# A change to a kernel

A Trainium2 kernel in raw Bass. Each change is traced through the code before it is run; then its result is given, and at the end why.

## The inputs

From the reference program:

~~~python
D_MODEL = 1024
BATCH = 1
SEQ = 512
DEPTH = 2
GRID_W = 64
CTX_LEN = 256
HEAD_DIM = 64
ROPE_THETA = 10000.0
Q_BLOCK = 128
MLA_HEADS = 8
MLA_Q_RANK = 256
MLA_KV_RANK = 128
MLA_NOPE = 64
MLA_ROPE = 32
MLA_V = 64
SWA_HEADS = 8
SWA_KV_HEADS = 2
SWA_GROUP = SWA_HEADS // SWA_KV_HEADS
WINDOW = 128
DIFF_HEADS = D_MODEL // (2 * HEAD_DIM)
D_FF = 2816
ALPHA = (2 * DEPTH) ** 0.25
BETA = (8 * DEPTH) ** -0.25
LN_EPS = 1e-5
RMS_EPS = 1e-6
NEG_INF = -1e30
N_EVEN = (DEPTH + 1) // 2
N_ODD = DEPTH // 2
EVEN_Q_SIZES = (MLA_Q_RANK, SWA_HEADS * HEAD_DIM)
EVEN_KV_SIZES = (MLA_KV_RANK, MLA_ROPE, SWA_KV_HEADS * HEAD_DIM, SWA_KV_HEADS * HEAD_DIM)
EVEN_Q_COLS = sum(EVEN_Q_SIZES)
EVEN_IN = EVEN_Q_COLS + sum(EVEN_KV_SIZES)
EVEN_OUT = MLA_HEADS * MLA_V + SWA_HEADS * HEAD_DIM
DIFF_QK_COLS = DIFF_HEADS * 2 * HEAD_DIM
ODD_IN = 3 * DIFF_QK_COLS
ODD_OUT = DIFF_HEADS * 2 * HEAD_DIM
DEPTH_2 = 1
SSM_WIDTH = D_MODEL // 2
SSM_GROUP = 16
SSM_STATE = 64
DT_MIN = 1e-3
def setup_inputs(seed=0):
    out = dict(first_inputs(seed))
    for name, value in second_inputs(seed + 1).items():
        if name != "x":
            out[name + "_2"] = value
    return out
def setup_inputs(seed=0):
    import zlib
    import numpy as np
    out = dict(_drawn_inputs(seed))
    spreads = {}
    factors = {'b_mod': 7.227,
     'ln1_g': 2.992,
     'ln1_b': 2.835,
     'ln2_g': 3.077,
     'ffn_conv_b': 8.0,
     'mla_q_norm': 8.0,
     'mla_w_qb': 5.814,
     'mla_kv_norm': 8.0,
     'swa_sink': 31.842,
     'diff_lam_q1': 8.0,
     'diff_lam_k1': 5.751,
     'diff_lam_q2': 38.0,
     'diff_lam_k2': 64.0,
     'diff_subln_g': 64.0,
     'mix_norm_g_2': 2.919,
     'ssm_lam_re_2': 200.0,
     'q_norm_g_2': 29.467,
     'k_norm_g_2': 30.691,
     'cmp_pe_2': 12.269,
     'ffn_norm_g_2': 13.573,
     'ln2_b': 4.091,
     'ssm_lam_im_2': 42.776,
     'ssm_b_re_2': 57.928,
     'ssm_b_im_2': 57.464,
     'ssm_c_re_2': 57.408,
     'ssm_c_im_2': 57.296,
     'ssm_log_dt_2': 44.368}
    for name, (base, spread) in spreads.items():
        noise = np.random.default_rng([zlib.crc32(name.encode()), seed]).standard_normal(out[name].shape)
        drawn = base * np.exp(spread * noise) if base else spread * noise
        out[name] = jnp.asarray(drawn.astype(out[name].dtype))
    for name, factor in factors.items():
        out[name] = (out[name] * factor).astype(out[name].dtype)
    return out
~~~

## The kernel

This version passes the check below. Parts that the changes do not touch are left out, as marked.

~~~python
import math
from contextlib import ExitStack
import numpy as np
import concourse.bass as bass
from concourse import mybir
F32 = mybir.dt.float32
F32R = mybir.dt.float32r
I32 = mybir.dt.int32
ALU = mybir.AluOpType
ACT = mybir.ActivationFunctionType
AX_X = mybir.AxisListType.X
P = 128
D = 1024
KD = D // P
S, L = 512, 256
T = S + L
# ... lines 17 to 19 left out
HD = 64
MLA_H, NOPE, ROPE = 8, 64, 32
MLA_D = NOPE + ROPE
SWA_H, KV_H = 8, 2
DIFF_H = 8
# ... lines 25 to 28 left out
SSM_G, SSM_P, SSM_W = 32, 64, 16
SSM_T = SSM_G * SSM_P // P
CMP_BLOCK = 32
# ... lines 32 to 37 stand in the diff
HALF = 12
PLAIN = ("mod", "w_qb", "w_kvb", "cmp1", "cmp2")
PS_RING = 4
ALL = ((0, S, 0), (S, L, 1))
# ... lines 42 to 58 left out
def mod1_chunks(half, m, down=False):
    if down:
        step = HALF - 1 + m if half == 0 else None
    else:
        step = m - 1 if half == 0 else m - 1 + KD
# ... lines 64 to 73 left out
HEAD_OF = [p + 4 * t for p in range(4) for t in range(2)]
STEP = 4
CHUNKS = S // STEP
TURNED_AT = {14: (3, 2), 15: (1,), 17: (0,)}
EARLY = 2 * KD
def mod_steps():
    steps, given = [], {0: EARLY, 1: 0}
    def step(where, layer, n):
# ... lines 82 to 89 stand in the diff
        for down, tiles_ in ((False, ms), (True, range(KD if half == 0 else 0))):
            for m in tiles_:
                if mod1_chunks(half, m, down):
                    step(("ffn", half, down, m), 1, len(mod1_chunks(half, m, down)))
    step(("ffn", 1, True, 0), 1, 0)
# ... lines 95 to 102 stand in the diff
    for key in IN2:
        w += [("in2",) + key] + [chunk for at, chunk in CMP_AT if at == key]
    for m in range(KD):
        w += [("mg", m, b) for b in range(3)] + [("glu", m), ("ycy", m)]
    w += [("mix2", m) for m in range(KD)] + ff_chunks(2)
    return w
def chunk_floats(key):
    if key[0] == "down" and key[4] == 1:
# ... lines 111 to 116 stand in the diff
          ("lam", 4 * HD), ("subln", 1), ("mix_g", 8), ("ffn_g", 8), ("lam_re", 16), ("lam_im", 16),
          ("log_dt", 16), ("ssm_d", 4), ("conv2", 12), ("qn", 1), ("kn", 3), ("pe", 32), ("sel", 2)]
CONSTS = [("ident", 128), ("rot64", 128), ("rot32", 32), ("cos64", S), ("sin64", S),
          ("before", 128), ("after", 128), ("ones", 1), ("cmp_mask", 64),
          ("head_rows", 8), ("m1024", 128), ("m64", 128)]
def columns(table):
    at, out = 0, {}
# ... lines 124 to 129 left out
def build(nc, io, known):
# ... lines 131 to 133 left out
    s_index = {k: n for n, k in enumerate(splits)}
    msteps = mod_steps()
    m_index = {where: n for n, (where, _, _) in enumerate(msteps)}
    with ExitStack() as ctx:
        def sb(name, shape, dt=F32):
            return ctx.enter_context(nc.sbuf_tensor(name, shape, dt))
        X = sb("X", [P, KD, T])
# ... lines 141 to 144 left out
        Y = sb("Y", [P, Y_N])
        HS = nc.alloc_sbuf_tensor_at("HS", [P, H_N], F32R, offset=h_at)
# ... lines 147 to 160 left out
        PS = [PSA[:, i, :] for i in range(PS_RING)] + [PSF[:, 3584:4096], PSF[:, 3072:3584],
                                                       PSF[:, 512:1024], PSF[:, 1536:2048],
                                                       PSF[:, 2560:3072]]
        PAIR_T = PSF[:, 2048:3584]
        def const(name, rows=slice(0, P)):
            a, n = C_AT[name]
            return C[rows, a:a + n]
        def par(name, lo=0, n=None, rows=slice(0, P)):
            a, m = P_AT[name]
            return PR[rows, a + lo:a + lo + (m - lo if n is None else n)]
# ... lines 171 to 182 left out
        weights_split = sem("weights_split")
# ... lines 184 to 189 left out
        rope32_landed = sem("rope32_landed")
# ... lines 191 to 211 left out
        low_rank_normed = sem("low_rank_normed")
        low_rank_squared = sem("low_rank_squared")
# ... lines 214 to 225 left out
        rope_done = sem("rope_done")
# ... lines 227 to 237 left out
        psum_filled = [sem(f"psum_filled{i}") for i in range(len(PS))]
        psum_drained = [sem(f"psum_drained{i}") for i in range(len(PS))]
# ... lines 240 to 242 left out
        def one(name, key=None):
            given[name] = given.get(name, 0) + 1
            known[name, key] = given[name]
            return 1
        def value(name, key=None):
            return known.get((name, key), 1)
        def take(key, at=None):
            if at is None:
                given["jobs"] = given.get("jobs", -1) + 1
                at = given["jobs"] % PS_RING
            given["slot", at] = given.get(("slot", at), 0) + 1
            known["job", key] = (at, given["slot", at])
        def slot(key):
            return known.get(("job", key), (0, 1))[0]
        def turn(key):
            return known.get(("job", key), (0, 1))[1]
# ... lines 259 to 262 left out
        def w_last_job(key, *chunk):
            known["chunk", w_index[chunk]] = ("job", key)
# ... lines 265 to 284 left out
        def part(buf, at, *dims):
            n = int(np.prod(dims))
            v = buf[:, at:at + n]
            if len(dims) == 1:
                return v
            names = "abcd"[:len(dims)]
            return v.rearrange(f"p ({' '.join(names)}) -> p {' '.join(names)}",
                               **dict(zip(names, dims)))
        HT2 = part(HS, 0, 2, KD, T)
# ... lines 294 to 301 stand in the diff
        PTSWA = part(Y, 16 * T, 2, 2 * T)
        QA = part(Y, 20 * T, 2, T)
        KVA = part(Y, 22 * T, T)
        KR = part(Y, 23 * T, T)
# ... lines 306 to 316 left out
        MEANS = {T: part(Y, 16896, P), S: HTMP[:, 0, S:S + P]}
        ROOTS = {T: part(Y, 17024, P), S: HTMP[:, 0, S + P:T]}
        ROOTS2, MIX_SUM = HTMP[:, 1, S:S + P], HTMP[:, 1, S + P:T]
        SQUARES = {"ln1_0": (part(Y, 10240, KD, S), part(Y, 8192, KD, L)),
# ... lines 321 to 325 left out
        for m, at, rest in ((4, 0, 7680), (5, 2048, 8192), (6, 4096, 8704), (7, 10240, 17664)):
# ... lines 327 to 333 left out
        for chunk, buf, at in ((("up", 0, 1), YS, 12288), (("gate", 0, 2), YS, 14336),
                               (("diff_in", 3), YS, 10240), (("diff_in", 4), YS, 12288),
                               (("up", 1, 1), HS, 8192), (("gate", 1, 2), HS, 10240),
                               (("in2", "u", 3), YS, 0), (("in2", "cb", 0), YS, 2048),
                               (("up", 2, 1), YS, 16384), (("gate", 2, 2), YS, 12288)):
# ... lines 339 to 384 left out
        BP = {3: BB, 2: part(H32, 8192, 2, SSM_T, 32), 1: part(H32, 9216, 2, SSM_T, 32)}
# ... lines 386 to 389 left out
        NP = [part(Y, at, 1024) for at in (8192, 9216, 10240, 14848)]
# ... lines 391 to 449 left out
        HOME_FREE = {"ln1_0": lambda k: 0, "ln2_0": lambda k: 6 if k > 2 else 4, "ln1_1": lambda k: 4,
                     "ln2_1": lambda k: 5 if k > 3 else 4, "ffn_norm": lambda k: 5 if k > 3 else 4}
        REST_FREE = {"ln2_0": lambda k: KD - 1, "ln2_1": lambda k: 7 if k > 3 else 6,
                     "ffn_norm": lambda k: 7 if k > 3 else 6}
        block = ctx.enter_context(nc.Block())
        SWA_UNITS = [("swa", p, i) for p in range(SWA_H // 2) for i in range(6)]
        MLA_UNITS = [("mla", p, i) for p in range(MLA_H // 2) for i in range(6)]
# ... lines 457 to 463 stand in the diff
        def key_tiles(u):
            kind, h, i = u
# ... lines 466 to 501 left out
        def _(sp):
# ... lines 503 to 514 left out
            for c in range(3, len(wplan)):
                if c == W_RING:
                    sp.dma_start(C[:], io["consts"]).then_inc(consts_landed, 16)
                if c >= W_RING:
                    before = wplan[c - W_RING]
                    if before in s_index:
                        sp.wait_ge(weights_split, s_index[before] + 1)
# ... lines 522 to 529 left out
        def _(pe):
# ... lines 531 to 541 left out
            def parts(chunk, cols=P):
                home = split_home(s_index[chunk])
                k = chunk_floats(chunk) // cols
                return home[:, :, 0:k * cols].rearrange("p a (k c) -> p a k c", c=cols)
            def products(out, w, x, first, last):
                mm(out, w[0], x[0], first, False)
                mm(out, w[0], x[1], False, False)
                return mm(out, w[1], x[0], False, last)
            def tile(key, chunk, src, rngs, K=KD, k0=0, release=True, at=None, between=None):
                pe.wait_ge(weights_split, s_index[chunk] + 1)
                w = parts(chunk)
                take(key, at)
                if turn(key) > 1:
                    pe.wait_ge(psum_drained[slot(key)], turn(key) - 1)
                ps = PS[slot(key)]
                for k in range(K):
                    for lo, n, _ in rngs:
                        ins = products(ps[:, lo:lo + n], (w[:, 0, k0 + k], w[:, 1, k0 + k]),
                                       (src[:, 0, k, lo:lo + n], src[:, 1, k, lo:lo + n]),
                                       k == 0, k == K - 1)
                    if k == K - 1:
                        ins.then_inc(psum_filled[slot(key)], 1)
                    if between:
# ... lines 565 to 584 stand in the diff
                    ins = mm(out[g:g + 32, :], silu_c[:, k, :], w[:, k, :], k < 4, k >= 4)
                return ins
            def early_products(q):
                key = ("early", q, "products")
# ... lines 589 to 594 left out
            def early_sums(q):
# ... lines 596 to 599 left out
                pe.wait_ge(psum_drained[slot(("early", q, "products"))], turn(("early", q, "products")))
# ... lines 601 to 603 left out
            def mod_matmuls(n, ps):
                sums, products = mod_columns(n)
# ... lines 606 to 625 left out
            def first_tiles(jobs, name, src, rngs, between=None):
                ws = []
                for key, chunk in jobs:
                    pe.wait_ge(weights_split, s_index[chunk] + 1)
# ... lines 630 to 645 left out
            def mean(key, name, tiles, rngs, ready=None):
                def rhs(k, lo, n):
                    return tiles(k)[:, lo:lo + n]
                take(key)
                if turn(key) > 1:
                    pe.wait_ge(psum_drained[slot(key)], turn(key) - 1)
                ps = PS[slot(key)]
                K = ready[1]
                for k in range(K):
                    ready[0](k)
                    for lo, n, _ in rngs:
                        ins = mm(ps[:, lo:lo + n], const(name), rhs(k, lo, n), k == 0, k == K - 1)
                ins.then_inc(psum_filled[slot(key)], 1)
            def first_tiles_of(jobs, name, src, rngs, between, last=1):
# ... lines 660 to 663 left out
                for r, (lo, n, _) in enumerate(rngs):
                    for k in range(KD):
                        pe.wait_ge(input_ready, value("input_ready", (name, r, k)))
                        for (key, chunk), w in zip(jobs, ws):
                            if r == k == 0:
                                pe.wait_ge(weights_split, s_index[chunk] + 1)
# ... lines 670 to 687 left out
            def column_sums(key, what, r, ks):
                lo, n, _ = norm_ranges(key)[r]
                q = n // 4
                for k in ks:
                    if k == 0:
                        fixed((key, what, r), 5)
                    if what == "mean":
                        tile_ = made_by(key, r, k)
                        pe.wait_ge(psum_drained[slot(tile_)], turn(tile_))
                        src = X[:, k, lo:lo + n]
                    else:
                        pe.wait_ge(squared, value("squared", (key, r, k)))
                        src = SQUARES[key][r][:, k, :]
# ... lines 701 to 712 left out
            def spread(key, what, r):
# ... lines 714 to 716 left out
                if what == "mean":
                    pe.wait_ge(psum_drained[5], turn((key, "mean", r)))
# ... lines 719 to 764 left out
            def rotate(key, src, name="rot64", rows=slice(0, P)):
                take((key, "rot"))
                if turn((key, "rot")) > 1:
                    pe.wait_ge(psum_drained[slot((key, "rot"))], turn((key, "rot")) - 1)
                ps = PS[slot((key, "rot"))]
                mm(ps[rows, 0:S], const(name, rows), src, True, True).then_inc(psum_filled[slot((key, "rot"))], 1)
            def pair_attention(units, score, values):
# ... lines 772 to 785 left out
                def transposes(u, n):
# ... lines 787 to 791 left out
                    for t in range(2):
                        pe.wait_ge(psum_drained[slot((u, "scores", t))], turn((u, "scores", t)))
                        rows = pair_rows(u, n, t)
# ... lines 795 to 798 left out
                def output(u, n):
# ... lines 800 to 806 left out
                    tiles = key_tiles(u)
# ... lines 808 to 833 left out
            def down_tile(key, chunks, ms, rngs, n, wait=False, release=True, at=None, between=None):
# ... lines 835 to 837 left out
                for c, chunk in enumerate(chunks):
                    pe.wait_ge(weights_split, s_index[chunk] + 1)
# ... lines 840 to 899 left out
            def early_modulation(k):
                if k % 2 == 0 and k < 6:
                    early_sums(k // 2 + 1)
                elif k % 2 and k < 5:
                    early_products(k // 2 + 2)
            first_tiles([(key, ("even_in", n)) for n, key in enumerate(EVEN_JOBS[:3])], "even", HT2, ALL,
                        early_modulation)
# ... lines 907 to 942 stand in the diff
            wq = [W[:, w_slot("w_qb", k), 0:768] for k in range(2)]
            for h in range(MLA_H):
                project(("qm", h), lambda k: wq[k][:, h * MLA_D:(h + 1) * MLA_D], 2,
# ... lines 946 to 951 stand in the diff
            for h in range(MLA_H):
                project(("km", h), lambda k: w[:, h * HD:(h + 1) * HD], 1,
                        lambda k, lo, n: KVA[:, lo:lo + n], ALL, slice(0, HD))
                pe.wait_ge(psum_drained[slot(("qm", h))], turn(("qm", h)))
                rotate(("qm", h), QM[64:96, h, 0:S], "rot32", slice(64, 96))
# ... lines 957 to 964 left out
            pe.wait_ge(rope_done, value("rope_done", ("qm", MLA_H - 1)))
# ... lines 966 to 972 left out
            def mix0_tile(m, r, between):
                tile(("mix0", r, m), ("mix0", m), HT2, ALL[r:r + 1], release=r == 1 and m < 3, at=m % 3,
                     between=between)
# ... lines 976 to 1012 left out
            for g in range(2):
                for c in range(4):
                    chunk = ("diff_in", 16 + 4 * g + c)
                    pe.wait_ge(weights_split, s_index[chunk] + 1)
                    w = parts(chunk, S)
                    for t in range(6):
# ... lines 1019 to 1029 left out
                        if g and c == 3 and t in (3, 4):
                            if t == 3:
                                for what in ("dq", "dk"):
                                    pe.wait_ge(rope_done, value("rope_done", (what, 7)))
# ... lines 1034 to 1414 left out
        def _(act):
            def link(ins):
                n = steps["act_step"] = steps["act_step"] + 1
                ins.then_inc(act_step, 1)
                act.wait_ge(act_step, n)
            def copy_out(key, dst, rows=slice(0, P), lo=0, n=T, scale=1.0, func=ACT.Copy):
                act.wait_ge(psum_filled[slot(key)], turn(key))
                ps = PS[slot(key)]
                act.activation(dst, ps[rows, lo:lo + n], func, scale=scale).then_inc(psum_drained[slot(key)], 1)
            def root(key, dst, n, which, scale=1.0, rows=slice(0, P)):
                act.wait_ge(psum_filled[slot(key)], turn(key))
                ps = PS[slot(key)]
                act.activation(dst, ps[rows, 0:n], ACT.Sqrt, bias=eps[rows, which:which + 1],
                               scale=scale).then_inc(psum_drained[slot(key)], 1)
# ... lines 1429 to 1437 left out
            def more_weights(chunk):
                for n in parts_due(steps["rounded"], chunk):
                    round_weights(n)
# ... lines 1441 to 1446 left out
            def norm_of(key):
# ... lines 1448 to 1532 left out
                for k in range(KD + 1):
# ... lines 1534 to 1538 left out
                    if k in EXTRA_AT[key]:
                        last = made_by(key, 1, KD - 1)
                        act.wait_ge(psum_filled[slot(last)], turn(last))
# ... lines 1542 to 1556 left out
            def pair_attention(units):
                for n in range(len(units) + 1):
                    if n < len(units):
                        u = units[n]
                        w = len(key_tiles(u)) * P + (u[0] == "swa")
                        top, sums, _ = pair_stat(n)
                        for t in range(2):
                            key = (u, "scores", t)
                            act.wait_ge(row_max, value("row_max", (u, t)))
                            if u[0] == "mla" and 2 * n + t >= 3:
                                m = n - 2 + t
                                act.wait_ge(psum_filled[slot((units[m], "turned"))], turn((units[m], "turned")))
                            act.activation(pair_rows(u, n, t)[:, 0:w], PS[slot(key)][:, 0:w], ACT.Exp,
                                           bias=top[:, t:t + 1], accum_out=sums[:, t:t + 1])\
                                .then_inc(psum_drained[slot(key)], 1)
                    if n >= 1:
                        u = units[n - 1]
                        w = len(key_tiles(u)) * P
                        if n >= 3:
                            turned_read(act, units[n - 3])
                        act.wait_ge(psum_filled[slot((u, "turned"))], turn((u, "turned")))
                        act.activation(pair_turned(u, n - 1)[:, 0:2 * w], PAIR_T[:, 0:2 * w], ACT.Copy)\
                            .then_inc(psum_drained[slot((u, "turned"))], 1)
            def feed_forward(f, n):
                for half, ms in halves():
# ... lines 1582 to 1585 left out
                    for m in ms:
# ... lines 1587 to 1591 left out
                        if f < 2:
                            act.activation(gc, ps[:, 0:n], ACT.Identity,
                                           scale=par("conv_w", f * 66 + 22 + m, 1),
                                           bias=par("conv_b", f * 22 + m, 1)).then_inc(gate_begun, one("gate_begun", (f, m)))
# ... lines 1596 to 1632 left out
            act.wait_ge(input_ready, value("input_ready", ("even", KD - 1)))
            act.dma_start(Y[:, 25 * T:25 * T + 2 * S], io["rope32"]).then_inc(rope32_landed, 16)
            for n, key in enumerate(EVEN_JOBS):
                what, m = key[0], key[-1]
                if what == "qa":
                    act.wait_ge(psum_filled[slot(key)], turn(key))
                    act.activation(SQ[:, m, :], PS[slot(key)][:, 0:T], ACT.Square).then_inc(low_rank_squared, one("low_rank_squared", m))
                    copy_out(key, QA[:, m, :])
                elif what == "qs":
                    copy_out(key, QS[:, m, :], scale=HD ** -0.5)
                elif what == "kva":
# ... lines 1644 to 1664 stand in the diff
                copy_out(("km", h), KM[0:HD, h, :], slice(0, HD))
            for m in range(6):
                copy_out(("vm", m), VM[:, m, :], n=512)
            more_weights(("w_kvb",))
            pair_attention(MLA_UNITS)
# ... lines 1670 to 1681 left out
            def keep_values(g, j):
                key = ("dv", g, j)
                act.wait_ge(psum_filled[slot(key)], turn(key))
                act.activation(VD[:, 2 * j:2 * j + 2, g * S:(g + 1) * S],
                               PS[slot(key)][:].rearrange("p (t c) -> p t c", t=2),
                               ACT.Copy).then_inc(psum_drained[slot(key)], 1)
# ... lines 1688 to 1724 left out
            last = ("head_sum", DIFF_H - 1)
            act.wait_ge(psum_drained[slot(last)], turn(last))
            act.activation(stat[:, 96:128], stat[:, 96:128], ACT.Sqrt, scale=1.0 / P)\
                .then_inc(head_rooted, one("head_rooted"))
            for h in range(DIFF_H):
                act.wait_ge(psum_drained[slot(("head_inverse", h))], turn(("head_inverse", h)))
                act.activation(HS2[:, 0, h, :], OD[:, h, :], ACT.Copy).then_inc(input_rounded, one("input_rounded", ("head", h)))
# ... lines 1732 to 1757 left out
            def keep_kernels():
# ... lines 1759 to 1761 left out
                for r in range(4):
                    rows = slice(32 * r, 32 * r + 32)
# ... lines 1764 to 1778 left out
            def hidden_values():
                key = ("hidden", 1)
                act.wait_ge(psum_filled[slot(key)], turn(key))
                for m in range(2):
                    src = PS[slot(key)][:, 32 * m:32 * m + 32].rearrange("p (g c) -> p g c", g=2)
# ... lines 1784 to 1873 left out
        def _(pool):
            def link(ins):
                n = steps["pool_step"] = steps["pool_step"] + 1
                ins.then_inc(pool_step, 1)
                pool.wait_ge(pool_step, n)
# ... lines 1879 to 1894 left out
            pool.memset(eps[:, 1:2], RMS_EPS).then_inc(constants_set, one("constants_set"))
            pool.wait_ge(condition_ready, value("condition_ready"))
# ... lines 1897 to 1902 stand in the diff
            scale_normed("diff", "mix1", S)
            scale_normed(1, ("down", 1), S)
# ... lines 1905 to 1917 left out
            last = ("down", 1, 0, KD - 1)
            pool.wait_ge(b_bar, value("b_bar", 0))
            pool.wait_ge(psum_filled[slot(last)], turn(last))
# ... lines 1921 to 1923 left out
        def _(dve):
            def link(ins):
                n = steps["dve_step"] = steps["dve_step"] + 1
                ins.then_inc(dve_step, 1)
                dve.wait_ge(dve_step, n)
            tt, ts, stt = dve.tensor_tensor, dve.tensor_scalar, dve.scalar_tensor_tensor
# ... lines 1930 to 1937 left out
            def modulation(where):
                n = m_index[where]
                key, now = ("mods", n), msteps[n][2]
                sums, products = mod_columns(n)
# ... lines 1942 to 1954 left out
            def split_weights(n):
# ... lines 1956 to 1958 left out
                tt(home[:, 1, 0:f], W[:, c % W_RING, 0:f], home[:, 0, 0:f].bitcast(F32), ALU.subtract)\
                    .then_inc(weights_split, 1)
                steps["split"] = n + 1
            def more_weights(chunk):
                for n in parts_due(steps["split"], chunk):
                    split_weights(n)
# ... lines 1965 to 1982 left out
            def rope(key, dst, rows=slice(0, P), tab="64", tmp=None):
                tmp = ROT[:, 0:S] if tmp is None else tmp
                cos, sin = ((const("cos64", rows), const("sin64", rows)) if tab == "64"
                            else (ROPE32[rows, 0, :], ROPE32[rows, 1, :]))
                dve.wait_ge(psum_filled[slot((key, "rot"))], turn((key, "rot")))
                ps = PS[slot((key, "rot"))]
                tt(tmp[rows], ps[rows, 0:S], sin, ALU.mult).then_inc(psum_drained[slot((key, "rot"))], 1)
                link(tt(dst, dst, cos, ALU.mult))
                tt(dst, dst, tmp[rows], ALU.add).then_inc(rope_done, one("rope_done", key))
                dve.wait_ge(rope_done, value("rope_done", key))
# ... lines 1993 to 2019 left out
            def norm_of(key, gate, after=None):
# ... lines 2021 to 2045 left out
                def centre(r, ks):
                    lo, n, _ = ranges[r]
                    dve.wait_ge(psum_filled[spread_at(r)], turn((key, "spread", "mean", r)))
# ... lines 2049 to 2054 left out
                def inverse(r):
                    q = ranges[r][1] // 4
                    root = ROOTS[n_all][:, 0:q]
                    dve.wait_ge(psum_drained[5], turn((key, "var", r)))
                    dve.reciprocal(root, root).then_inc(inverted, one("inverted", (key, r)))
# ... lines 2060 to 2065 left out
                    stt(total, PS[8][:, q:2 * q], 2.0, total, ALU.mult, ALU.add).then_inc(psum_drained[8], 1)
                    dve.wait_ge(psum_drained[8], turn((key, "mix", r)))
                    tt(total, total, root, ALU.mult).then_inc(mix_sums, one("mix_sums", r))
# ... lines 2069 to 2101 left out
                def rest(r, k):
                    lo, n, _ = ranges[r]
                    if r == 0 and key in REST_FREE:
                        last = made_by(key, 1, REST_FREE[key](k))
                        dve.wait_ge(psum_filled[slot(last)], turn(last))
# ... lines 2107 to 2156 left out
                        centre(1, (2 * k - 12, 2 * k - 11))
                normalise(0, during)
                if not EXTRA_AT[key]:
# ... lines 2160 to 2166 stand in the diff
                    tile_, at = first_tile + u[1], slice((u[2] - 1) * P, (u[2] + 1) * P)
                    plain, hi, lo = HT32[:, 1, tile_, at], HT2[:, 0, tile_, at], HT2[:, 1, tile_, at]
                    ps = PS[slot(key)]
# ... lines 2170 to 2174 left out
                for n in range(len(units) + 3):
# ... lines 2176 to 2185 left out
                                ins = dve.tensor_copy(ps[:, w:w + 1], par("sink", 2 * u[1] + t, 1))
# ... lines 2187 to 2201 left out
                    if 1 <= n <= len(units):
                        u = units[n - 1]
                        for t in range(2):
# ... lines 2205 to 2210 stand in the diff
                for half, ms in halves():
                    def activation_rest(m):
# ... lines 2213 to 2291 left out
            def next_inputs(j):
                src, dst = BP[j + 1], BP[j]
# ... lines 2294 to 2381 left out
            for q in range(4):
                early_sums(q)
                dve.wait_ge(x_landed[q], 16)
                for k in (2 * q, 2 * q + 1):
                    modulate(0, 0, ALL, k, "even")
                for k in (2 * q, 2 * q + 1):
# ... lines 2388 to 2417 stand in the diff
            pair_attention(MLA_UNITS, 0)
            dve.wait_ge(residual_scaled, value("residual_scaled", "mix0"))
            norm_of("ln1_0", lambda m, s: MOD[:, 0, 16 + m, s:s + 1], (0, 1))
            feed_forward(0, ALL)
# ... lines 2422 to 2443 left out
            for n in range(len(units) + 6):
# ... lines 2445 to 2462 left out
                if 1 <= n <= len(units):
# ... lines 2464 to 2470 left out
                    stt(p0, p1, ratio, p0, ALU.mult, ALU.add).then_inc(rows_normalised, one("rows_normalised", u))
            dve.wait_ge(head_rooted, value("head_rooted"))
            dve.reciprocal(stat[:, 96:128], stat[:, 96:128]).then_inc(head_inverted, one("head_inverted"))
# ... lines 2474 to 2496 left out
            def in2(key):
# ... lines 2498 to 2503 left out
                elif what in ("kc", "vc"):
# ... lines 2505 to 2507 left out
                    for half in range(2):
                        rows = slice(64 * half, 64 * half + 64)
                        pe_ = par("pe", 16 * which, 16, rows).unsqueeze(2).broadcast_to((64, 16, 16))
                        for g in range(2):
                            of = slice(64 * g, 64 * g + 64)
                            src = ps[of, 0:S].rearrange("p (b j s) -> p j b s", b=16, s=2)[:, :, :, half]
# ... lines 2514 to 2624 left out
                    dve.tensor_reduce(FOLD, const("ident").rearrange("p (g c) -> p c g", g=4), AX_X, ALU.add)\
# ... lines 2626 to 2634 left out
            for g in range(2):
                rows, cols_ = slice(HD * g, HD * g + HD), slice(16 * g, 16 * g + 16)
# ... lines 2637 to 2668 left out
            for n in range(len(NSA_UNITS) + 6):
                if n in (6, 8, 10):
                    more_weights(("in2", "vg", (n - 6) // 2))
                if n < len(NSA_UNITS):
# ... lines 2673 to 2675 left out
                    both = PS[slot(key)].rearrange("p (t c) -> p t c", t=2)
# ... lines 2677 to 2682 left out
                if 2 <= n < len(NSA_UNITS) + 2:
# ... lines 2684 to 2691 left out
                    for t in range(2):
                        rows = NP[(n - 2) % 4][:, t * S:t * S + w]
# ... lines 2694 to 2746 left out
def tiles(a):
    return a.reshape(-1, P, a.shape[-1]).transpose(1, 0, 2)
def column(v):
    return v.reshape(-1, P).T
def pack_weights(i):
    def cols(w, at, n=P):
        return tiles(w[:, at:at + n])
    def by_pair(w, n):
        return np.concatenate([w[:, n * h:n * h + n] for h in HEAD_OF], 1)
    def one(key):
        what = key[0]
        if what == "mod":
# ... lines 2759 to 2773 stand in the diff
            w = i["mla_w_kvb"][0].reshape(P, MLA_H, 2, HD)
            return np.concatenate([w[:, :, 0].reshape(P, -1), w[:, :, 1].reshape(P, -1)], 1)
        if what == "diff_in" and key[1] >= 16:
            g, c = divmod(key[1] - 16, 4)
# ... lines 2778 to 2784 stand in the diff
                return cols(i["ffn_w_" + what][f], P * m)
            return cols(i["ffn_w_gate_up_2"][0], (D_FF if what == "up" else 0) + P * m)
# ... lines 2787 to 2791 left out
        if what == "in2":
# ... lines 2793 to 2799 left out
            if name == "vg":
                both = tiles(np.concatenate([w[:, 2944:3072], w[:, 3200:3328], by_pair(w[:, 3328:3352], 3)], 1))
# ... lines 2802 to 2819 left out
    for n, key in enumerate(plan):
# ... lines 2821 to 2823 left out
def pack_params(i):
    def states(v):
        return v.reshape(SSM_T, P).T
    def rows(v, n=1):
        return np.broadcast_to(v.reshape(1, -1), (P, v.size))
    cols = {
        "c": np.stack([column(i["c"][0]), column(i["c_ctx"])], 2),
        "b_mod": np.concatenate([column(i["b_mod"][0]), column(i["b_mod"][1])], 1),
# ... lines 2832 to 2838 stand in the diff
        "mix_g": column(i["mix_norm_g_2"][0]), "ffn_g": column(i["ffn_norm_g_2"][0]),
        "lam_re": states(i["ssm_lam_re_2"][0]), "lam_im": states(i["ssm_lam_im_2"][0]),
        "log_dt": states(np.repeat(i["ssm_log_dt_2"][0], SSM_P)),
        "ssm_d": column(i["ssm_d_2"][0]),
        "conv2": np.concatenate([column(i["conv_w_2"][0, j]) for j in range(3)], 1),
# ... lines 2844 to 2849 left out
        cols[n] = np.concatenate([column(i[n][0]), column(i[n][1])], 1)
# ... lines 2851 to 2859 left out
def constants():
    c = {"ident": np.eye(P)}
    pos = np.arange(S)
    def rope(dim):
        q = dim // 4
        f = np.float32(10000.0) ** (-np.arange(q, dtype=np.float32) / np.float32(q))
        ar = (pos // GRID_W).astype(np.float32)[:, None] * f
        ac = (pos % GRID_W).astype(np.float32)[:, None] * f
        cos = np.concatenate([np.cos(ar)] * 2 + [np.cos(ac)] * 2, 1).T
        sin = np.concatenate([-np.sin(ar), np.sin(ar), -np.sin(ac), np.sin(ac)], 1).T
        perm = np.zeros((dim, dim))
        for m in range(dim):
            perm[m + q if (m // q) % 2 == 0 else m - q, m] = 1
        return cos, sin, perm
# ... lines 2874 to 2890 left out
    return np.concatenate([c[n] for n, _ in CONSTS], 1).astype(np.float32), rope32.reshape(P, -1)
# ... lines 2892 to 2914 left out
~~~

## The check

Each version is built for the chip and then run in the instruction-level simulator with its race detector on. The run must end, and the outputs must be finite and agree with the reference within bounds. A version can fail by a data race, a semaphore race, a deadlock, NaN or inf, wrong values, a read of memory that it has not written, or a refusal by the build. The simulator fills memory that was never written with NaN and refuses most reads of bytes that still belong to an earlier tile.

## Change 1, to the kernel above

~~~diff
--- before.py
+++ after.py
@@ -32,6 +32,7 @@
 N_CMP = S // CMP_BLOCK
 NSA_H = 8
 VG_N = 2 * P + 3 * NSA_H
+VR_N = P + ROPE
 CHUNK = 1024
 W_RING = 4
 R_RING = 3
@@ -82,8 +83,8 @@
         a = given[layer]
         given[layer] += n
         steps.append((where, layer, range(a, a + n)))
-    for n in range(9):
-        step(("even", n), 0, 1)
+    for n in range(7):
+        step(("even", n), 0, 1 if n < 5 else 2)
     for n in range(1, 24):
         step(("swa", n), 0, 1)
     for half, ms in halves():
@@ -95,8 +96,10 @@
     return steps
 def plan_weights():
     w = [("even_in", 0), ("even_in", 1)]
-    for n in range(2, 11):
+    for n in range(2, 7):
         w += [("even_in", n), ("mod", 0, EARLY + n - 2)]
+    w += [("even_in", 7), ("even_in", 8)] + [("mod", 0, EARLY + n) for n in (5, 6)]
+    w += [("even_in", 9)] + [("mod", 0, EARLY + n) for n in (7, 8)]
     w += [("mod", 0, n) for n in range(EARLY + 9, 48)] + [("w_qb", 0), ("w_qb", 1), ("w_kvb",)]
     w += [("mix0", m) for m in range(KD)] + ff_chunks(0)
     w += [("diff_in", n) for n in range(24)] + [("mix1", m) for m in range(KD)] + ff_chunks(1)
@@ -111,6 +114,8 @@
         return ((HALF if key[2] == 0 else MF - HALF) - 8) * P
     if key[0] == "in2" and key[1] == "vg":
         return VG_N * (3 if key[2] < 2 else 2)
+    if key in (("even_in", 7), ("even_in", 8)):
+        return 4 * VR_N
     return {"w_qb": 768, "cmp2": 384}.get(key[0], CHUNK)
 PARAMS = [("c", 16), ("b_mod", 96), ("ln1_g", 16), ("ln1_b", 16), ("ln2_g", 16), ("ln2_b", 16),
           ("conv_w", 2 * 3 * MF), ("conv_b", 2 * MF), ("q_norm", 2), ("kv_norm", 1), ("sink", 8),
@@ -294,8 +299,8 @@
         HS2 = part(HS, 0, 2, KD, S)
         HT32 = part(H32, 0, 2, KD, T)
         QS = part(Y, 0, 4, T)
-        KS = part(Y, 4 * T, KV_H, T)
-        VS = part(Y, 6 * T, 6, P)
+        KS = part(Y, 4 * T, 1, T)
+        VS = part(Y, 5 * T, 6, VR_N)
         SQ = part(Y, 7 * T, 3, T)
         RST = part(Y, 10 * T, 2, T)
         PSWA = part(Y, 12 * T, 4, T)
@@ -457,7 +462,7 @@
         DIFF_UNITS = [("diff", h, i) for h in range(DIFF_H) for i in range(4)]
         NSA_UNITS = [("nsa", p, i, b) for p in range(NSA_H // 2) for i in range(4) for b in range(2)]
         EVEN_JOBS = ([("qa", 0), ("qa", 1)] + [("qs", m) for m in range(4)]
-                     + [("kva",), ("kr",), ("ks", 0), ("ks", 1), ("vs",)])
+                     + [("ks", 0), ("vs",), ("kva",)])
         def head_at(n, lag):
             h = (n - lag) // 4
             return h if (n - lag) % 4 == 0 and 0 <= h < DIFF_H else None
@@ -565,20 +570,22 @@
                         between(k)
                 if release:
                     w_last_job(key, *chunk)
-            def token_major(key, chunk, src, tiles, n):
-                pe.wait_ge(weights_split, s_index[chunk] + 1)
-                w = parts(chunk, n)
+            def shared_values(key):
+                chunks = [("even_in", 7), ("even_in", 8)]
+                pe.wait_ge(weights_split, s_index[chunks[1]] + 1)
+                w = [parts(chunk, VR_N) for chunk in chunks]
                 take(key)
                 if turn(key) > 1:
                     pe.wait_ge(psum_drained[slot(key)], turn(key) - 1)
-                ps = PS[slot(key)]
-                for t in tiles:
+                for t in range(6):
+                    at = (t // 3) * S + (t % 3) * VR_N
                     for k in range(KD):
-                        x = [src[:, a, k, t * P:(t + 1) * P] for a in range(2)]
-                        ins = products(ps[:, t * n:(t + 1) * n], x, (w[:, 0, k], w[:, 1, k]),
+                        x = [HT2[:, a, k, t * P:(t + 1) * P] for a in range(2)]
+                        ins = products(PS[slot(key)][:, at:at + VR_N], x, (w[k // 4][:, 0, k % 4], w[k // 4][:, 1, k % 4]),
                                        k == 0, k == KD - 1)
                 ins.then_inc(psum_filled[slot(key)], 1)
-                w_last_job(key, *chunk)
+                for chunk in chunks:
+                    w_last_job(key, *chunk)
             def products_of(out, w):
                 for k in range(KD):
                     g = 32 * (k % 4)
@@ -907,36 +914,37 @@
             pe.wait_ge(consts_landed, 16)
             pe.wait_ge(psum_drained[slot(("early", 3, "sums"))], turn(("early", 3, "sums")))
             modulation(("even", 0))
-            for n in range(3, 11):
+            for n in range(3, 9):
                 key, last = EVEN_JOBS[n], EVEN_JOBS[n - 1]
                 if key == ("vs",):
-                    token_major(key, ("even_in", n), HT2, range(6), P)
+                    shared_values(key)
                 else:
-                    tile(key, ("even_in", n), HT2, ALL)
+                    tile(key, ("even_in", n if n < 7 else 9), HT2, ALL)
                 modulation(("even", n - 2))
-                if last[0] in ("qs", "ks", "kr"):
+                if last[0] in ("qs", "ks"):
                     pe.wait_ge(psum_drained[slot(last)], turn(last))
-                    if last[0] == "kr":
-                        rotate(last, KR[64:96, 0:S], "rot32", slice(64, 96))
-                    else:
-                        rotate(last, (QS if last[0] == "qs" else KS)[:, last[1], 0:S])
+                    rotate(last, (QS if last[0] == "qs" else KS)[:, last[1], 0:S])
                 if n == 7:
                     pe.wait_ge(low_rank_squared, value("low_rank_squared", 1))
                     mean(("qa_ms",), "m1024", lambda k: SQ[:, k, :], ALL, (lambda k: None, 2))
-                if n == 8:
-                    pe.wait_ge(low_rank_squared, value("low_rank_squared", 2))
-                    mean(("kva_ms",), "m1024", lambda k: SQ[:, 2, :], ALL, (lambda k: None, 1))
             pe.wait_ge(psum_drained[slot(("vs",))], turn(("vs",)))
             for m in range(4):
                 pe.wait_ge(rope_done, value("rope_done", ("qs", m)))
-            for g in range(KV_H):
-                pe.wait_ge(rope_done, value("rope_done", ("ks", g)))
+            pe.wait_ge(rope_done, value("rope_done", ("ks", 0)))
             def swa_score(u, t, j, n):
                 _, p, i = u
                 r = slice(HD * t, HD * t + HD)
-                return QS[r, p, i * P:(i + 1) * P], KS[r, p // 2, j * P:(j + n) * P]
+                return QS[r, p, i * P:(i + 1) * P], KS[r, 0, j * P:(j + n) * P]
             pair_attention(SWA_UNITS, swa_score,
-                           lambda u, t, j: VS[:, j, (u[1] // 2) * HD:(u[1] // 2 + 1) * HD])
+                           lambda u, t, j: VS[:, j, t * HD:(t + 1) * HD])
+            pe.wait_ge(low_rank_squared, value("low_rank_squared", 2))
+            mean(("kva_ms",), "m1024", lambda k: SQ[:, 2, :], ALL, (lambda k: None, 1))
+            take(("kr",))
+            if turn(("kr",)) > 1:
+                pe.wait_ge(psum_drained[slot(("kr",))], turn(("kr",)) - 1)
+            for t in range(6):
+                ins = pe.transpose(PS[slot(("kr",))][0:96, t * P:(t + 1) * P], VS[:, t, HD:VR_N], const("ident"))
+            ins.then_inc(psum_filled[slot(("kr",))], 1)
             pe.wait_ge(low_rank_normed, value("low_rank_normed", 0))
             for k in range(2):
                 pe.wait_ge(weights_landed[w_slot("w_qb", k)], w_turn("w_qb", k))
@@ -946,6 +954,8 @@
                         lambda k, lo, n: QA[:, k, lo:lo + n], ALL, slice(0, MLA_D))
             for k in range(2):
                 w_last_job(("qm", MLA_H - 1), "w_qb", k)
+            pe.wait_ge(psum_drained[slot(("kr",))], turn(("kr",)))
+            rotate(("kr",), KR[64:96, 0:S], "rot32", slice(64, 96))
             pe.wait_ge(low_rank_normed, value("low_rank_normed", 1))
             pe.wait_ge(weights_landed[w_slot("w_kvb")], w_turn("w_kvb"))
             w = W[:, w_slot("w_kvb"), :]
@@ -1644,21 +1654,22 @@
                     act.wait_ge(psum_filled[slot(key)], turn(key))
                     act.activation(SQ[:, 2, :], PS[slot(key)][:, 0:T], ACT.Square).then_inc(low_rank_squared, one("low_rank_squared", 2))
                     copy_out(key, KVA)
-                elif what == "kr":
-                    copy_out(key, KR[64:96, :], slice(64, 96))
                 elif what == "ks":
                     copy_out(key, KS[:, m, :])
                 else:
-                    copy_out(key, Y[:, 6 * T:7 * T])
-                if n < 10:
-                    more_weights(("even_in", n))
-                if 2 <= n < 10:
-                    more_weights(("mod", 0, EARLY + n - 2))
+                    act.wait_ge(psum_filled[slot(key)], turn(key))
+                    act.activation(VS.rearrange("p (a t) c -> p a (t c)", a=2),
+                                   PS[slot(key)].rearrange("p (a c) -> p a c", a=2)[:, :, 0:3 * VR_N],
+                                   ACT.Copy).then_inc(psum_drained[slot(key)], 1)
+                if n < 8:
+                    more_weights(("even_in", n if n < 7 else 8))
+                if 2 <= n < 8:
+                    more_weights(("mod", 0, msteps[m_index["even", n - 2]][2][-1]))
                 if n == 7:
                     root(("qa_ms",), RST[:, 0, :], T, 1, 4.0)
-                if n == 8:
-                    root(("kva_ms",), RST[:, 1, :], T, 1, 8.0)
             pair_attention(SWA_UNITS)
+            root(("kva_ms",), RST[:, 1, :], T, 1, 8.0)
+            copy_out(("kr",), KR[64:96, :], slice(64, 96))
             for h in range(MLA_H):
                 copy_out(("qm", h), QM[0:MLA_D, h, :], slice(0, MLA_D), scale=MLA_D ** -0.5)
             for h in range(MLA_H):
@@ -1897,6 +1908,7 @@
             scale_residual("even", "mix0", T)
             pool.wait_ge(rope_done, value("rope_done", ("kr",)))
             pool.wait_ge(psum_filled[slot(("qm", 0))], turn(("qm", 0)))
+            pool.wait_ge(low_rank_normed, value("low_rank_normed", 1))
             pool.tensor_copy(KM[64:96, :, :], KR[64:96, :].unsqueeze(1).broadcast_to((32, MLA_H, T))).then_inc(shared_key_spread, one("shared_key_spread"))
             pool.wait_ge(shared_key_spread, value("shared_key_spread"))
             scale_normed(0, ("down", 0), T)
@@ -2160,7 +2172,7 @@
                     weights_up_to(EXTRA[key][1])
                 inverse(1)
                 normalise(1, lambda k: None)
-            def pair_attention(units, first_tile):
+            def pair_attention(units, first_tile, between=None):
                 def keep_output(u):
                     key = out_job(u)
                     dve.wait_ge(psum_filled[slot(key)], turn(key))
@@ -2205,6 +2217,8 @@
                             dve.wait_ge(psum_drained[slot((u, "scores", t))], turn((u, "scores", t)))
                         _, sums, inverse = pair_stat(n - 1)
                         dve.reciprocal(inverse, sums).then_inc(sums_inverted, one("sums_inverted", u))
+                    if between:
+                        between(n)
             def feed_forward(f, rngs):
                 n = T if rngs is ALL else S
                 gate = None if f == 2 else lambda m, s: MOD[:, f, 40 + m, s:s + 1]
@@ -2388,30 +2402,33 @@
                     input_rest("even", k, T)
             dve.wait_ge(consts_landed, 16)
             mid = slice(64, 96)
-            for n in range(11):
-                if n < 10:
-                    more_weights(("even_in", n))
+            for n in range(9):
+                if n < 8:
+                    more_weights(("even_in", n if n < 7 else 8))
                 if n >= 2:
                     ring_modulation(("even", n - 2))
-                if 2 <= n < 10:
-                    more_weights(("mod", 0, EARLY + n - 2))
+                if 2 <= n < 8:
+                    more_weights(("mod", 0, msteps[m_index["even", n - 2]][2][-1]))
                 last = EVEN_JOBS[n - 1]
                 if n >= 3 and last[0] in ("qs", "ks"):
                     rope(last, (QS if last[0] == "qs" else KS)[:, last[1], 0:S])
-                elif n >= 3 and last[0] == "kr":
-                    dve.wait_ge(rope32_landed, 16)
-                    rope(last, KR[mid, 0:S], mid, "32")
-                if n == 8:
+            def norm_queries(n):
+                if n == 1:
                     dve.wait_ge(psum_drained[slot(("qa_ms",))], turn(("qa_ms",)))
-                    link(dve.reciprocal(RST[:, 0, :], RST[:, 0, :]))
-                    for m in range(2):
-                        ins = stt(QA[:, m, :], QA[:, m, :], par("q_norm", m, 1), RST[:, 0, :], ALU.mult, ALU.mult)
-                    ins.then_inc(low_rank_normed, one("low_rank_normed", 0))
-                if n == 9:
-                    dve.wait_ge(psum_drained[slot(("kva_ms",))], turn(("kva_ms",)))
-                    link(dve.reciprocal(RST[:, 1, :], RST[:, 1, :]))
-                    stt(KVA, KVA, par("kv_norm"), RST[:, 1, :], ALU.mult, ALU.mult).then_inc(low_rank_normed, one("low_rank_normed", 1))
-            pair_attention(SWA_UNITS, 4)
+                if 1 <= n <= 6:
+                    piece = RST[:, 0, (n - 1) * P:n * P]
+                    link(dve.reciprocal(piece, piece))
+                if n in (7, 8):
+                    m = n - 7
+                    ins = stt(QA[:, m, :], QA[:, m, :], par("q_norm", m, 1), RST[:, 0, :], ALU.mult, ALU.mult)
+                    if m:
+                        ins.then_inc(low_rank_normed, one("low_rank_normed", 0))
+            pair_attention(SWA_UNITS, 4, norm_queries)
+            dve.wait_ge(psum_drained[slot(("kva_ms",))], turn(("kva_ms",)))
+            link(dve.reciprocal(RST[:, 1, :], RST[:, 1, :]))
+            stt(KVA, KVA, par("kv_norm"), RST[:, 1, :], ALU.mult, ALU.mult).then_inc(low_rank_normed, one("low_rank_normed", 1))
+            dve.wait_ge(rope32_landed, 16)
+            rope(("kr",), KR[mid, 0:S], mid, "32")
             for h in range(MLA_H):
                 rope(("qm", h), QM[mid, h, 0:S], mid, "32")
             more_weights(("w_kvb",))
@@ -2759,15 +2776,17 @@
             return cols(i["w_mod"][key[1]], P * key[2])
         if what == "even_in":
             w, n = i["ab_w_in"][0], key[1]
-            if n < 7:
+            w = np.concatenate([w[:, 0:256], by_pair(w[:, 256:768], HD), w[:, 768:]], 1)
+            if n < 2:
                 return cols(w, P * n)
-            if n == 7:
-                out = np.zeros((D, P), w.dtype)
-                out[:, 64:96] = w[:, 896:928]
-                return tiles(out)
-            if n < 10:
-                return tiles(np.concatenate([w[:, 928 + 64 * (n - 8):992 + 64 * (n - 8)]] * 2, 1))
-            return cols(w, 1056)
+            if n < 6:
+                return cols(w, P * n)
+            if n == 6:
+                return cols(w, 928)
+            if n == 9:
+                return cols(w, 768)
+            both = tiles(np.concatenate([w[:, 1056:1184], w[:, 896:928]], 1))
+            return both[:, 4 * (n - 7):4 * (n - 7) + 4]
         if what == "w_qb":
             return i["mla_w_qb"][0][P * key[1]:P * key[1] + P]
         if what == "w_kvb":
@@ -2778,7 +2797,10 @@
             return cols(i["diff_w_in"][0], 2 * D + S * g, S)[:, 2 * c:2 * c + 2]
         if what in ("mix0", "mix1", "mix2", "diff_in"):
             name = {"mix0": "ab_w_out", "mix1": "diff_w_out", "mix2": "w_out_2", "diff_in": "diff_w_in"}[what]
-            return cols(i[name][0], P * key[1])
+            w = i[name][0]
+            if what == "mix0":
+                w = np.concatenate([w[0:512], by_pair(w[512:1024].T, HD).T], 0)
+            return cols(w, P * key[1])
         if what in ("gate", "up"):
             f, m = key[1:]
             if f < 2:
@@ -2832,7 +2854,7 @@
         "conv_w": np.concatenate([column(i["ffn_conv_w"][f, j]) for f in range(2) for j in range(3)], 1),
         "conv_b": np.concatenate([column(i["ffn_conv_b"][f]) for f in range(2)], 1),
         "q_norm": column(i["mla_q_norm"][0]), "kv_norm": column(i["mla_kv_norm"][0]),
-        "sink": rows(i["swa_sink"][0]),
+        "sink": rows(i["swa_sink"][0][HEAD_OF]),
         "lam": np.concatenate([rows(i[n][0]) for n in ("diff_lam_q1", "diff_lam_k1", "diff_lam_q2",
                                                        "diff_lam_k2")], 1),
         "subln": column(i["diff_subln_g"][0]),
~~~

### Trace

1. The hunks in order.
 - `VR_N = P + ROPE` = 160.
 - `mod_steps`: 7 "even" steps instead of 9, the last two with two chunks each.
 - `plan_weights`: `even_in` falls from 11 chunks to 10, with 7 and 8 adjacent.
 - `chunk_floats`: 640 for chunks 7 and 8.
 - Buffers: KS becomes one tile at 4T, VS becomes 6x160 at 5T.
 - `EVEN_JOBS`: 9 jobs; "kr" and "ks" 1 are gone and "kva" is last.
 - `shared_values` replaces `token_major`.
 - PE: loop bounds, `swa_score`, value slices, `kva_ms` after SWA, "kr" by transposes, its rotation after the qm projections.
 - ACT: the VS copy, `more_weights` arguments, the later root and KR copy.
 - Pool: one added wait on `low_rank_normed`.
 - DVE: a `between` hook, `norm_queries`, KVA norm and kr rope after SWA.
 - Packing: `by_pair` for queries and mix0 rows, `HEAD_OF` for the sink.

2. Modulation counts. Steps 0..4 take mod 16..20, step 5 takes 21 and 22, step 6 takes 23 and 24. The plan lists 16..20, then 21, 22, then 23, 24, then `range(EARLY + 9, 48)` from 25. PE calls even 0, then n-2 = 1..6. DVE calls n-2 = 0..6. All agree at seven.

3. Weight ring. Plan positions are e6=10, m20=11, e7=12, e8=13, m21=14, m22=15, e9=16, m23=17, m24=18. With W_RING 4, e8 replaces m19 (position 9), e9 replaces e7, m23 replaces e8, and m24 replaces m21. Does the two-chunk step stall? m21 and m22 need e6 split and m20 used, both before PE n=7. m24 needs m21, used at n=7, before its own use at n=8. No cycle.

4. Split homes. Could e9 be needed before anything splits it? If R_RING homes rotate, e9 (split 9) takes e6's home, free after the ks job (6). ACT at n=7 calls `more_weights(("even_in", 8))` after copying vs, and DVE calls the same at n=7. ACT calls it after job n was drained, so it must look ahead of the named chunk. In the version before, chunk 10 was never named either, though its job needed it. The body of `parts_due` is left out; four positions beyond e8 is 17, which includes e9. PE's job 8 comes after ACT's vs drain, and the vs job itself uses e7 and e8. No cycle is visible.

5. Packing. `both` is [P, 8, 160]; each half is 4x160 = 640, as `chunk_floats` says, and `w[k // 4][:, 0, k % 4]` reads it back for k = 0, 3, 4, 7. Source columns: kva 768:896, rope 896:928, keys 928:1056, values 1056:1184. Chunk 6 is `cols(w, 928)` and chunk 9 is `cols(w, 768)`. The `by_pair` permutation keeps the width of 512. Right.

6. Heads. `HEAD_OF` is [0, 4, 1, 5, 2, 6, 3, 7]. Pair p has head p at t=0, which uses KV head 0, and head p+4 at t=1, which uses KV head 1. KS rows 64t and VS columns 64t match. Output tile 4+p holds the same pair, and the mix0 rows 512:1024 are permuted alike. `par("sink", 2 * u[1] + t)` reads the permuted sink. The values are consistent.

7. PSUM for vs. The offsets are 0, 160, 320, 512, 672, 832, each 160 wide, ending at 480 and 992. No group crosses the 512-float bank. The groups run one after another, so a later start flag clears only finished groups, harmless by the Trainium skill's PSUM page. One fill, one drain. The ACT view [P, 2, 480] equals VS's two groups of three tiles.

8. Space. KS is 3072..3840 and VS is 3840..4800, below SQ at 5376. No growth.

9. kr. `VS[:, t, HD:VR_N]` is 96 columns: 64 of value head 1, then 32 of kr. The transpose puts kr on rows 64..95, which `copy_out(("kr",), KR[64:96, :], slice(64, 96))` reads. Each 128-wide output stays in one bank. VS was waited for by `psum_drained[slot(("vs",))]`. Operands are fp32 in SBUF with PSUM output, legal for PE.

10. In the lines printed before SWA, PE does not wait for `qa_ms` or kva to be drained. Could PAIR_T (2048:3584) overwrite them? The transposes wait for `psum_drained` of the scores, raised by ACT's Exp, which is behind root(qa_ms) and the kva copies in ACT's strict FIFO. Mods are read by DVE before its row maxima, which the Exp waits for. The score slots' own waits are left out. Closed for the transposes.

11. After SWA, `mean(("kva_ms",), ...)` takes a ring slot and waits only for that slot's turn. If it is slot 3, PS[4] (3584:4096) overlaps it, and DVE may still be reading the last output. The lines of PE's `pair_attention` that would guard this are left out. The previous version ran eight qm jobs at this point, covering all four slots, and its DVE norms were already done, so its printed waits ordered nothing here either. A guard must exist in `pair_attention` or `project`; which one is not printed. Open, small.

12. Ring count, if mods use the ring: before 11+9+7+2 = 29, after 9+7+6+2+1 = 25. The difference is 4, so later jobs keep their slots.

13. `norm_queries`. n=1 waits for the qa_ms root, n=1..6 invert 128 columns each (768), each with `link`; n=7, 8 scale QA, and the increment is on m=1. DVE runs n to 26, so all are reached. PE waits for value 1 before qm. KVA's increment is the second. Order matches `one`.

14. Deadlock after SWA. PE: kva_ms, kr, wait normed 0, qm0..7, rot kr, wait normed 1, km. ACT: root, KR copy, qm, km. DVE: KVA norm, rope kr, rope qm. Rot kr needs only ACT's KR copy; normed 1 comes before rope kr. No cycle.

15. Longer lifetimes. SQ[2] (9T) now lives through SWA and RST[1] (11T) is used after it; PSWA starts at 12T, PTSWA at 16T, and QA at 20T. Pool's KM write gained `low_rank_normed` 1, which orders it after DVE's read of RST[1]. ACT's km copies follow PE's wait for the same value. Would ACT's qm copies hit RST[1]? The addresses of QM and KM are left out. If QM lay over RST[1], the copy could race, since the qm jobs wait only for value 1. The Pool wait suits KM being there. VS may lie under QM, but its transposes precede qm0 on PE, where the Trainium skill's tensor page states matmuls complete in order.

16. Weighing. No certain fault was found: permutations, widths, counts and semaphore totals agree. The riskiest new access is DVE's late read of RST[1], closed against Pool by `pool.wait_ge(low_rank_normed, ...)` and against the km copies by PE's wait. Left open are QM's address and the slot 3 guard, either of which would be a data race. A pass is the likelier forecast.

Verdict before the run: it passes the check (chance of passing: 75 in 100).

### Result

The version passed the check. It also gave the right result on a Trainium2 chip.

## Why change 1 passed

A near version deadlocked:

~~~text
DeadlockException: Deadlock detected!
simulate(): machine quiescent with 32 timeline(s) still parked — deadlock:
  core 0 I-157: parked on SemWait { wait: SyncWait { sync_type: semaphore, id: 173, ant_name: Some("psum_filled2"), wait_mode: sem_ge_imm, wait_value: Some(38), wait_reg: None }, receive_overhead_ns: 0 }
  core 0 I-18319: parked on SemWait { wait: SyncWait { sync_type: semaphore, id: 172, ant_name: Some("psum_filled1"), wait_mode: sem_ge_imm, wait_value: Some(34), wait_reg: None }, receive_overhead_ns: 8 }
[cut]
~~~

From that version to this one:

~~~diff
--- before.py
+++ after.py
@@ -2429,7 +2429,7 @@
             stt(KVA, KVA, par("kv_norm"), RST[:, 1, :], ALU.mult, ALU.mult).then_inc(low_rank_normed, one("low_rank_normed", 1))
             dve.wait_ge(rope32_landed, 16)
+            rope(("kr",), KR[mid, 0:S], mid, "32")
             for h in range(MLA_H):
                 rope(("qm", h), QM[mid, h, 0:S], mid, "32")
-            rope(("kr",), KR[mid, 0:S], mid, "32")
             more_weights(("w_kvb",))
             pair_attention(MLA_UNITS, 0)
~~~

The tightest place is the four-slot ring after SWA. PE now issues `rotate(("kr",), ...)` before the km loop, and that loop alternates `project(("km", h), ...)` with `rotate(("qm", h), ...)`. If each takes one slot, the order is kr, km0, qm0, km1, qm1, so the qm1 rotation reuses kr's slot. `rotate` then waits for `psum_drained` at `turn - 1`. For a rotation, that increment comes from the first multiply in DVE's `rope`.

This version calls `rope(("kr",), ...)` before the qm ropes, in PE's fill order, so the slot is released.

The near version called it after them. DVE finished qm0 and waited for qm1 to be filled, PE waited for kr to be drained, and kr's rope stood behind qm1's on DVE. Of the two `psum_filled` waits in the message, slot 1 at 34 is likely ACT waiting for km2, the next job in the ring after qm1's rotation, and slot 2 at 38 is likely SP waiting for vm5, the last job that uses `w_kvb`. The message does not name the jobs or engines. The deciding rule comes from the code: a ring slot must be drained before its next turn, so a consumer may not put off an early job behind later ones that reuse its slot. `project`'s body is left out, but the wait in `rotate` is printed.

The trace in hindsight. The forecast was right. Step 14 decided the deadlock question, with the right DVE order but not the ring argument. It is false at "Rot kr needs only ACT's KR copy": `rotate` also waits for `psum_drained` of its slot at `turn - 1`. Its PE list ends in km and omits the eight qm rotations, the first reuse of kr's slot among them.

Step 4 rested on the unprinted `parts_due`. Step 12 assumed that modulations use the ring. Its 25 includes kr's rotation, which now follows the qm jobs. By its own count the qm jobs come after 24 takes instead of 29, so "later jobs keep their slots" is false for them and can hold only from km0 on. Steps 11 and 15 left the slot 3 guard and QM's address open. The clean race-detector run reports no fault at either; it does not show which line guards them.

To carry over. When a job moves to another place in a PSUM ring, list the producer's takes in order up to the first reuse of its slot, and check that the consumer's program reaches the drain of that job before it waits for the job that reuses the slot.
